# A change to a kernel

A Trainium2 kernel in raw Bass. Each change is traced through the code before it is run; then its result is given, and at the end why.

## The inputs

From the reference program:

~~~python
D_MODEL = 2048
BATCH = 1
SEQ = 256
DEPTH = 1
DEC_BATCH = 8
DEC_SEQ = 8
PAST_LEN = 256
PAGE_SIZE = 128
HEAD_DIM = 128
NSA_HEADS = 8
NSA_KV_HEADS = 2
NSA_GROUP = NSA_HEADS // NSA_KV_HEADS
CMP_LEN = 32
CMP_STRIDE = 16
SEL_BLOCK = 64
SEL_TOP_N = 16
WINDOW = 512
FORCE_BONUS = 1.0e4
MOBA_HEADS = 4
MOBA_BLOCK = 256
MOBA_TOP_K = 3
MEM_HEADS = 4
N_MEM = 256
NSA_Q_BLOCK = 64
MOBA_Q_BLOCK = 32
NSA_WIDTH = NSA_HEADS * HEAD_DIM
NSA_KV_WIDTH = NSA_KV_HEADS * HEAD_DIM
MOBA_WIDTH = MOBA_HEADS * HEAD_DIM
MEM_WIDTH = MEM_HEADS * HEAD_DIM
N_BRANCH = 3
IN_SPLITS = (NSA_WIDTH, 2 * NSA_KV_WIDTH, 2 * NSA_KV_WIDTH, 2 * NSA_KV_WIDTH, 3 * NSA_HEADS, NSA_WIDTH,
             MOBA_WIDTH, 2 * MOBA_WIDTH, MOBA_WIDTH, MEM_WIDTH, MEM_WIDTH, N_BRANCH * D_MODEL)
IN_WIDTH = sum(IN_SPLITS)
RMS_EPS = 1e-6
NEG_INF = -1e30
kernel_name = 'hybrid_nsa_moba_memory_step'
_drawn_inputs = setup_inputs
def setup_inputs(seed: int = 0) -> dict:
    key = jax.random.key(seed)
    ks = jax.random.split(key, 24)
    f32 = jnp.float32
    n_pages = PAST_LEN // PAGE_SIZE
    n_pool = (5 * DEC_BATCH * n_pages + 3) // 4
    win_rows = min(WINDOW, PAST_LEN)
    def nrm(k, shape, scale):
        return jax.random.normal(k, shape, f32) * scale
    page_table = jax.random.permutation(ks[0], n_pool)[:DEC_BATCH * n_pages].reshape(DEC_BATCH, n_pages).astype(jnp.int32)
    return {
        'x_prompt': nrm(ks[1], (BATCH, SEQ, D_MODEL), 1.0),
        'x_sample': nrm(ks[2], (DEC_BATCH, DEC_SEQ, D_MODEL), 1.0),
        'cache_cmp_kv': nrm(ks[3], (DEPTH, n_pool, PAGE_SIZE, 2, NSA_KV_HEADS, HEAD_DIM), 1.0),
        'cache_sel_kv': nrm(ks[4], (DEPTH, n_pool, PAGE_SIZE, 2, NSA_KV_HEADS, HEAD_DIM), 1.0),
        'cache_moba_kv': nrm(ks[5], (DEPTH, n_pool, PAGE_SIZE, 2, MOBA_HEADS, HEAD_DIM), 1.0),
        'cache_win_kv': nrm(ks[6], (DEPTH, DEC_BATCH, win_rows, 2, NSA_KV_HEADS, HEAD_DIM), 1.0),
        'cache_mem_kv': nrm(ks[7], (DEPTH, DEC_BATCH, N_MEM, 2, MEM_HEADS, HEAD_DIM), 1.0),
        'page_table': page_table,
        'mem_prompt': nrm(ks[8], (BATCH, N_MEM, D_MODEL), 1.0),
        'norm_g': 1.0 + nrm(ks[9], (DEPTH, D_MODEL), 0.1),
        'w_in': nrm(ks[10], (DEPTH, D_MODEL, IN_WIDTH), D_MODEL ** -0.5),
        'phi_pos': nrm(ks[11], (DEPTH, 2, CMP_LEN, HEAD_DIM), 0.1),
        'phi_w1': nrm(ks[12], (DEPTH, 2, CMP_LEN, HEAD_DIM, HEAD_DIM), (CMP_LEN * HEAD_DIM) ** -0.5),
        'phi_w2': nrm(ks[13], (DEPTH, 2, HEAD_DIM, HEAD_DIM), HEAD_DIM ** -0.5),
        'mem_norm_g': 1.0 + nrm(ks[14], (DEPTH, D_MODEL), 0.1),
        'w_mem_kv': nrm(ks[15], (DEPTH, D_MODEL, 2 * MEM_WIDTH), D_MODEL ** -0.5),
        'w_br_nsa': nrm(ks[16], (DEPTH, NSA_WIDTH, D_MODEL), NSA_WIDTH ** -0.5),
        'w_br_moba': nrm(ks[17], (DEPTH, MOBA_WIDTH, D_MODEL), MOBA_WIDTH ** -0.5),
        'w_br_mem': nrm(ks[18], (DEPTH, MEM_WIDTH, D_MODEL), MEM_WIDTH ** -0.5),
        'w_out': nrm(ks[19], (DEPTH, D_MODEL, D_MODEL), D_MODEL ** -0.5),
        'final_norm_g': 1.0 + nrm(ks[20], (D_MODEL,), 0.1),
    }
def setup_inputs(seed=0):
    import zlib
    import numpy as np
    out = dict(_drawn_inputs(seed))
    spreads = {}
    factors = {'phi_pos': 5.805}
    for name, (base, spread) in spreads.items():
        noise = np.random.default_rng([zlib.crc32(name.encode()), seed]).standard_normal(out[name].shape)
        drawn = base * np.exp(spread * noise) if base else spread * noise
        out[name] = jnp.asarray(drawn.astype(out[name].dtype))
    for name, factor in factors.items():
        out[name] = (out[name] * factor).astype(out[name].dtype)
    return out
~~~

## The kernel

This version passes the check below. Parts that the changes do not touch are left out, as marked.

~~~python
import numpy as np
import concourse.bass as bass
from concourse import mybir
from contextlib import ExitStack
P = 128
D_MODEL, SEQ, DEC_BATCH, DEC_SEQ, PAST, PAGE = 2048, 256, 8, 8, 256, 128
HD, NSA_H, GROUPS, MOBA_H, MEM_H, N_MEM = 128, 8, 2, 4, 4, 256
REP = NSA_H // GROUPS
CMP_LEN, CMP_STRIDE = 32, 16
N_CMP = SEQ // CMP_STRIDE - 1
EPS = 1e-6
NEG = -1e30
# ... lines 13 to 15 left out
HEADS = NSA_H + MOBA_H + MEM_H
# ... lines 17 to 22 left out
NG = 3 * NSA_H
# ... lines 24 to 54 left out
def build(nc, A):
    ctx = ExitStack()
    with ctx:
# ... lines 58 to 82 left out
        vis_cmp = fixed("vis_cmp", [P, 2, NSA_H])
# ... lines 84 to 199 left out
        (s_ready, vc_rdy, max_rdy, exp_done, p_ready, pt_ready, pt_copied, o_ready, o_copied, z_rdy, z_tanh, z_done, g0_rdy,
         smp_saved, pt_win_copied) = [sem(n) for n in ("s_ready vc_rdy max_rdy exp_done p_ready pt_ready pt_copied o_ready "
# ... lines 202 to 228 left out
        def _(sp):
# ... lines 230 to 296 left out
            for i in range(NSA_H):
                weight_tile(1, J_Z + i + 1)
                if i == NSA_H - 1:
                    sp.wait_ge(o_ready, NSA_H)
# ... lines 301 to 304 left out
                if i == NSA_H - 2:
                    sp.wait_ge(s_ready, 3 * NSA_H)
# ... lines 307 to 309 left out
                if i == NSA_H - 1:
# ... lines 311 to 328 left out
        def _(pool):
# ... lines 330 to 343 left out
            for k in range(3):
                for h in range(NSA_H):
# ... lines 346 to 375 left out
            pool.wait_ge(s_ready, 3 * NSA_H)
            for b in range(DEC_BATCH):
# ... lines 378 to 382 left out
                nc.gpsimd.tensor_copy(qb_pad[:, :, 0:DEC_SEQ], q_smp[:, b, NSA_H:HEADS, :]).then_inc(b_staged, 1)
                if b == 0:
                    pool.wait_ge(o_ready, NSA_H)
# ... lines 386 to 405 left out
        def _(act):
# ... lines 407 to 564 left out
            for i in range(NSA_H):
# ... lines 566 to 568 left out
                act.wait_ge(o_ready, i + 1)
                nc.scalar.activation(o_t[:, i, 0:SEQ], OB[:, 0:SEQ], ACT.Copy)
                nc.scalar.activation(o_t[:, i + NSA_H, 0:SEQ], OB[:, SEQ:2 * SEQ], ACT.Copy).then_inc(o_copied, 1)
                if i + 1 < NSA_H:
# ... lines 573 to 580 left out
            for b in range(DEC_BATCH):
# ... lines 582 to 586 left out
                nc.scalar.activation(o_t[:, NSA_H:HEADS, SEQ + b * DEC_SEQ:SEQ + (b + 1) * DEC_SEQ],
# ... lines 588 to 632 left out
        def _(dve):
# ... lines 634 to 760 left out
                    split_lo(u, k + (J_MEM + 3))
            for k in range(2):
                for u in range(2):
                    dve.wait_ge(mm_done[u], J_CMP + k + 2)
                    ch.link(nc.vector.tensor_tensor(kv_t[:, 2 * k + u, :], W[u][:, 0:TOK], inv[:], ALU.mult))
                    dve.sem_inc(w_free[u], 1)
                    rows = kv_t[:, 2 * k + u, 0:SEQ].rearrange("p (g n s) -> p g s n", g=PAGES, s=CMP_STRIDE)
                    nc.vector.tensor_copy(cmp_t[:, k, 2 * DEC_BATCH + u, :].rearrange("p (g s n) -> p g s n", g=PAGES, s=CMP_STRIDE),
                                          rows).then_inc(own_cmp, 1)
                    split_lo(u, J_CMP + k + 1)
            ch.settle()
            def query_tile(u, j, slot):
                dve.wait_ge(mm_done[u], j + 2)
                nc.vector.scalar_tensor_tensor(slot, W[u][:, 0:TOK], SCALE, inv[:], ALU.mult, ALU.mult).then_inc(w_free[u], 1)
                split_lo(u, j + 1)
            def cmp_low(c, q0, q1, count, half=None):
                src, high, dst = raw_blocks(c, q0, q1, half), high_blocks(q0, q1, half), low_blocks(c, q0, q1, half)
                dve.wait_ge(c_hi_rdy, count)
                nc.vector.tensor_tensor(dst, src, high.bitcast(f32), ALU.subtract).then_inc(c_lo_rdy, 1)
            with dve.Fori(0, J_PHI - J_Q - 2) as k:
                for u in range(2):
                    query_tile(u, k + J_Q, one(q_t, k * 2 + u))
            cmp_low(0, 0, 2 * FIRST_SEQS, 1)
            for u in range(2):
                query_tile(u, J_PHI - 2, q_t[:, 8 + u, :])
            cmp_low(0, 2 * FIRST_SEQS, 2 * SEQS + 1, 2)
            for u in range(2):
                query_tile(u, J_PHI - 1, q_t[:, 10 + u, :])
            def hidden_in(c):
                first, second = ((S0, P0), (S1, P1))[c]
                rows = hx[:, c, 0:270].rearrange("p (q n) -> p q n", n=N_CMP)
                ch.link(nc.vector.tensor_copy(st[:, c:c + 1], first[:, 288:289]))
                ch.link(nc.vector.tensor_scalar_add(rows, first[:, 0:288].rearrange("p (q n) -> p q n", n=CMP_STRIDE)[:, :, 0:N_CMP], st[:, c:c + 1]))
                ch.link(nc.vector.tensor_copy(st[:, c:c + 1], second[:, 289:290]))
                nc.vector.scalar_tensor_tensor(rows, second[:, 0:288].rearrange("p (q n) -> p q n", n=CMP_STRIDE)[:, :, 1:CMP_STRIDE],
                                               st[:, c:c + 1], rows, ALU.add, ALU.add).then_inc(hid_x, 1)
            def hidden_out(c):
                dve.wait_ge(hid_e, c + 1)
                ch.link(nc.vector.tensor_scalar(he[:, c, 0:270], he[:, c, 0:270], 0.5, 0.5, ALU.mult, ALU.add))
                nc.vector.tensor_tensor(hid[:, c, :], hx[:, c, 0:270], he[:, c, 0:270], ALU.mult).then_inc(hid_rdy, 1)
            for k in range(4):
                query_tile(0, J_PHI + k, q_t[:, 12 + k, :])
                if k == 1:
                    cmp_low(1, 0, 2 * SEQS + 1, 3, 0)
                dve.wait_ge(mm_done[1], J_PHI + k + 2)
                dve.sem_inc(w_free[1], 1)
                if k % 2 == 1:
                    hidden_in(k // 2)
                if k < 3:
                    split_lo(1, J_PHI + k + 1)
                if k == 1:
                    cmp_low(1, 0, 2 * SEQS + 1, 4, 1)
                if k % 2 == 1:
                    hidden_out(k // 2)
            for n in range(4):
                dve.wait_ge(v_hi_rdy, n + 1)
                nc.vector.tensor_tensor(w_lo[:, 1, 4 * n:4 * n + 4], raw[:, 1, 4 * n:4 * n + 4], w_hi[:, 1, 4 * n:4 * n + 4].bitcast(f32),
                                        ALU.subtract).then_inc(v_lo_rdy, 1)
            dve.wait_ge(v_lo_rdy, 4)
            dve.sem_inc(lo_ready[1], 1)
            dve.wait_ge(kc_done, 1)
            nc.vector.tensor_copy(kc[:].rearrange("p s n -> p (s n)"), S2[:, 0:270]).then_inc(kc_rdy, 1)
            dve.wait_ge(kv_out, 32)
            dve.wait_ge(smp_saved, 2)
            for g in range(GROUPS):
                own = S2[:, (2 * DEC_BATCH + g) * N_CMP:(2 * DEC_BATCH + g + 1) * N_CMP]
                nc.vector.tensor_copy(kv_t[:, 3 + g, TOK - N_CMP:TOK], own)
                nc.vector.tensor_copy(kv_t[:, 4 + g, SEQ:SEQ + N_CMP], own).then_inc(kc_rdy, 1)
            def prompt_softmax(i):
                slope = slopes[:, i:i + 1]
                slope_x = slopes[:, i + NSA_H:i + NSA_H + 1]
                dve.wait_ge(s_ready, i * 3 + 1)
                nc.vector.tensor_tensor(p_c[:, 0, 0:N_CMP], S0[:, 0:N_CMP], mask_cmp[:, 0, 0:N_CMP], ALU.add)
                ch.link(nc.vector.tensor_tensor(p_c[:, 1, 0:N_CMP], S0[:, 384 + N_CMP:384 + 2 * N_CMP], mask_cmp[:, 1, 0:N_CMP], ALU.add))
                nc.vector.reduce_max(nmx[:, 0:2], p_c[:, :, 0:N_CMP], AX, negate=True).then_inc(max_rdy, 1)
                ch.link(nc.vector.scalar_tensor_tensor(p_sel[:], dist[:, 128:512], slope, S0[:, N_CMP:384 + N_CMP], ALU.mult, ALU.add))
                nc.vector.reduce_max(nmx[:, 2:3], p_sel[:, 0:128], AX, negate=True)
                nc.vector.reduce_max(nmx[:, 3:4], p_sel[:, 128:384], AX, negate=True).then_inc(max_rdy, 1)
                dve.wait_ge(s_ready, i * 3 + 2)
                ch.link(nc.vector.scalar_tensor_tensor(p_win[:], dist[:, 128:512], slope, S1[:, 0:384], ALU.mult, ALU.add))
# ... lines 841 to 846 stand in the diff
                    ch.link(nc.vector.scalar_tensor_tensor(p_x[:].rearrange("p q n -> p (q n)")[:, 0:384],
                                                           dist[:, 128:512], slope_x, S2[:, 0:384], ALU.mult, ALU.add))
                    nc.vector.reduce_max(nmx[:, 6:7], cross_rows(i, 0), AX, negate=True)
                    nc.vector.reduce_max(nmx[:, 7:8], cross_rows(i, 1), AX, negate=True).then_inc(max_rdy, 1)
                else:
                    ch.link(nc.vector.scalar_tensor_tensor(p_x[:].rearrange("p q n -> p (q n)"),
                                                           dist[:], slope_x, S2[:],
                                                           ALU.mult, ALU.add))
                    nc.vector.reduce_max(nmx[:, 6:8], p_x[:], AX, negate=True).then_inc(max_rdy, 1)
                dve.wait_ge(exp_done, i * 8 + 6)
                ch.link(nc.vector.reciprocal(rsc[:, 0:6], sums[:, 0:6]))
                def scale_p(p, n, q, br):
                    return nc.vector.tensor_scalar(p, p, rsc[:, n:n + 1], gate_rows[:, q, i * 3 + br:i * 3 + br + 1],
                                                   ALU.mult, ALU.mult)
                scale_p(p_c[:, 0, 0:N_CMP], 0, 0, 0)
                scale_p(p_c[:, 1, 0:N_CMP], 1, 1, 0)
                scale_p(p_sel[:, 0:128], 2, 0, 1)
                scale_p(p_sel[:, 128:384], 3, 1, 1).then_inc(p_ready, 1)
                scale_p(p_win[:, 0:128], 4, 0, 2)
                scale_p(p_win[:, 128:384], 5, 1, 2).then_inc(p_ready, 1)
                dve.wait_ge(exp_done, i * 8 + 8)
                ch.link(nc.vector.reciprocal(rsc[:, 6:8], sums[:, 6:8]))
                nc.vector.tensor_scalar_mul(cross_rows(i, 0), cross_rows(i, 0), rsc[:, 6:7])
                nc.vector.tensor_scalar_mul(cross_rows(i, 1), cross_rows(i, 1), rsc[:, 7:8]).then_inc(p_ready, 1)
            def sample_softmax(b):
                dve.wait_ge(bs_ready, b * 3 + 1)
                nc.vector.reduce_max(nmx[0:64, 1:2], S0[0:64, 272:272 + N_CMP], AX, negate=True)
                ch.link(nc.vector.tensor_tensor_reduce(out=pb_nsa[:, 0:KEYS_S], in0=S0[:, 0:KEYS_S], in1=bias_nsa[:], scale=1.0,
                                                       scalar=NEG, op0=ALU.add, op1=ALU.max, accum_out=st[:, 2:3]))
                nc.vector.tensor_scalar_mul(nmx[:, 0:1], st[:, 2:3], -1.0).then_inc(bmax_rdy, 1)
                dve.wait_ge(bs_ready, b * 3 + 2)
                ch.link(nc.vector.tensor_tensor_reduce(out=pb_moba[:, 0:KEYS_S], in0=S1[:, 0:KEYS_S], in1=bias_moba[:], scale=1.0,
                                                       scalar=NEG, op0=ALU.add, op1=ALU.max, accum_out=st[:, 3:4]))
                nc.vector.tensor_scalar_mul(nmx[:, 2:3], st[:, 3:4], -1.0).then_inc(bmax_rdy, 1)
                dve.wait_ge(bs_ready, b * 3 + 3)
                if b == 0:
                    dve.wait_ge(new_zero, 1)
                nc.vector.tensor_copy(vs_new[32:32 + N_CMP, 0:2 * P], S2[32:32 + N_CMP, 256:512]).then_inc(bvc_rdy, 1)
                nc.vector.reduce_max(nmx[:, 3:4], S2[:, 0:N_MEM], AX, negate=True).then_inc(bmax_rdy, 1)
                dve.wait_ge(bexp_done, b * 4 + 2)
                nc.vector.reciprocal(rsc[:, 0:1], sums[:, 0:1])
                ch.link(nc.vector.reciprocal(rsc[0:64, 1:2], sums[0:64, 1:2]))
                nc.vector.tensor_scalar(pb_nsa[:, 0:KEYS_S], pb_nsa[:, 0:KEYS_S], rsc[:, 0:1], gate_smp[:, b:b + 1], ALU.mult, ALU.mult)
                nc.vector.tensor_scalar(pb_nsa[0:64, 288:288 + N_CMP], pb_nsa[0:64, 288:288 + N_CMP], rsc[0:64, 1:2], gate_smpc[:, b:b + 1],
                                        ALU.mult, ALU.mult).then_inc(bp_ready, 1)
                dve.wait_ge(bexp_done, b * 4 + 4)
                nc.vector.reciprocal(rsc[:, 2:3], sums[:, 2:3])
                ch.link(nc.vector.reciprocal(rsc[:, 3:4], sums[:, 3:4]))
                nc.vector.tensor_scalar_mul(pb_moba[:, 0:KEYS_S], pb_moba[:, 0:KEYS_S], rsc[:, 2:3]).then_inc(bp_ready, 1)
                nc.vector.tensor_scalar_mul(pb_mem[:], pb_mem[:], rsc[:, 3:4]).then_inc(bp_ready, 1)
            with dve.Fori(0, 3) as k:
                for u in range(2):
                    value_tile(u, k + J_V, k + 2, TOK, inv)
            dve.wait_ge(kv_out, 32)
            dve.wait_ge(hid_rdy, 2)
            nc.vector.memset(vc_g[:], 0.0).then_inc(pc_zero, 1)
            nc.vector.memset(p_c[:], 0.0).then_inc(pc_zero, 1)
            dve.wait_ge(pc_zero, 2)
            prompt_softmax(0)
            for u in range(2):
                value_tile(u, J_V + 3, 5, TOK, inv)
            for u in range(2):
                dve.wait_ge(v_out[u], 16 * 7)
            def z_scaled(u, i):
                dve.wait_ge(mm_done[u], i + (J_Z + 2))
                ch.link(nc.vector.tensor_tensor(z_t[:, i * 2 + u, :], W[u][:, 0:TOK], inv[:], ALU.mult))
                dve.sem_inc(w_free[u], 1)
                dve.sem_inc(z_rdy, 1)
                split_lo(u, i + (J_Z + 1))
            def z_gated(u, i):
                slot = z_t[:, i * 2 + u, :]
                dve.wait_ge(z_tanh, i * 2 + (u + 1))
                nc.vector.scalar_tensor_tensor(slot, z_tmp[:], 1.0, slot, ALU.add, ALU.mult).then_inc(z_done, 1)
            for i in range(NSA_H):
                dve.wait_ge(pt_ready, i * 3 + 1)
                nc.vector.tensor_copy(pt_ab[:, 0, :], P0[:]).then_inc(pt_copied, 1)
                dve.wait_ge(pt_ready, i * 3 + 3)
                cols = 384 if i < MOBA_H else 512
                nc.vector.tensor_copy(pt_x[:].rearrange("p n q -> p (n q)")[:, 0:cols], S2[:, 0:cols]).then_inc(pt_copied, 1)
                z_scaled(0, i)
                if i + 1 < NSA_H:
# ... lines 928 to 942 left out
            for b in range(DEC_BATCH):
# ... lines 944 to 957 left out
                nc.vector.tensor_tensor(o_t[:, 0:NSA_H, SEQ + b * DEC_SEQ:SEQ + (b + 1) * DEC_SEQ],
# ... lines 959 to 973 left out
            dve.wait_ge(o_copied, NSA_H)
# ... lines 975 to 1080 left out
        def _(pe):
# ... lines 1082 to 1208 left out
            def prompt_scores(i):
                g = i // REP
                flat = kv_t[:].rearrange("p a c -> p (a c)")
                k0 = (g + 4) * TOK
                c0 = N_CMP + P
                nc.tensor.matmul(S0[:, 0:c0], q_t[:, i, 0:P], flat[:, k0 - N_CMP:k0 + P], start=True, stop=True)
                nc.tensor.matmul(S0[:, c0:c0 + SEQ + N_CMP], q_t[:, i, P:SEQ], flat[:, k0:k0 + SEQ + N_CMP],
                                 start=True, stop=True).then_inc(s_ready, 1)
                nc.tensor.matmul(S1[:, 0:128], q_t[:, i, 0:P], kv_t[:, g + 6, 0:P], start=True, stop=True)
                mm = nc.tensor.matmul(S1[:, 128:384], q_t[:, i, P:SEQ], kv_t[:, g + 6, 0:SEQ], start=True, stop=True)
                if i % REP == 0:
                    mm = nc.tensor.matmul(S1[0:N_CMP, 384:512], hid[:, 1, (2 * DEC_BATCH + g) * N_CMP:(2 * DEC_BATCH + g + 1) * N_CMP],
                                          w_phi2[:, 1, :], start=True, stop=True)
                mm.then_inc(s_ready, 1)
                c1 = P if i < MOBA_H else SEQ
                if i >= MOBA_H:
                    nc.tensor.matmul(S2[:, 0:P], q_t[:, i + NSA_H, 0:P], kv_t[:, i + 8, P:SEQ], start=True, stop=True)
                nc.tensor.matmul(S2[:, c1 - P:c1], q_t[:, i + NSA_H, 0:P], kv_t[:, i + 8, 0:P], start=True, stop=True)
                nc.tensor.matmul(S2[:, c1:c1 + SEQ], q_t[:, i + NSA_H, P:SEQ], kv_t[:, i + 8, 0:SEQ],
                                 start=True, stop=True).then_inc(s_ready, 1)
# ... lines 1229 to 1248 left out
            def prompt_values(i):
                g = i // REP
                pe.wait_ge(pt_copied, i * 2 + 2)
# ... lines 1252 to 1267 left out
                else:
                    for kb in range(2):
                        mm = nc.tensor.matmul(OB[:, SEQ:2 * SEQ], v_rows[:, kb, (i + 4) * P:(i + 5) * P], pt_x[:, kb, :],
                                              start=(kb == 0), stop=(kb == 1))
                mm.then_inc(o_ready, 1)
            def sample_scores(b):
                pe.wait_ge(b_staged, b * 3 + 3)
                pe.wait_ge(kt_in, b * 96 + 96)
                for g in range(GROUPS):
                    nc.tensor.matmul(S0[32 * g:32 * g + 32, 272:272 + N_CMP], q_smp[:, b, REP * g:REP * g + REP, :].rearrange("p h t -> p (h t)"),
                                     kc[:, b * 2 + g, :], start=True, stop=True)
                for n in range(4):
                    g = n % 2
                    mm = nc.tensor.matmul(S0[32 * n:32 * n + 32, 0:KEYS_S], q_smp[:, b, REP * g:REP * g + REP, :].rearrange("p h t -> p (h t)"), kt_nsa[:, n, :],
                                          start=True, stop=True)
                mm.then_inc(bs_ready, 1)
                for h in range(MOBA_H):
                    mm = nc.tensor.matmul(S1[32 * h:32 * h + 32, 0:KEYS_S], qb_pad[:, h, :], kt_moba[:, h, :], start=True, stop=True)
                mm.then_inc(bs_ready, 1)
                for g in range(GROUPS):
                    h0 = (b * 2 + g) * N_CMP
                    nc.tensor.matmul(S2[32:32 + N_CMP, 256 + g * P:256 + (g + 1) * P], hid[:, 1, h0:h0 + N_CMP], w_phi2[:, 1, :],
                                     start=True, stop=True)
                for h in range(MEM_H):
                    mm = nc.tensor.matmul(S2[32 * h:32 * h + 32, 0:N_MEM], qb_pad[:, MOBA_H + h, :], kt_mem[:, h, :], start=True, stop=True)
                mm.then_inc(bs_ready, 1)
            def sample_turn(b):
                for n, (bk, p) in enumerate(((P0, pb_nsa), (P1, pb_moba), (S2, pb_mem))):
                    pe.wait_ge(bp_ready, b * 3 + (n + 1))
                    for m in range(3 if n < 2 else 2):
                        mm = nc.tensor.transpose(bk[:, m * P:(m + 1) * P], p[:, m * P:(m + 1) * P], ident[:])
                    mm.then_inc(bpt_ready, 1)
            def sample_values(b):
                pe.wait_ge(bpt_copied, b * 3 + 3)
                pe.wait_ge(vs_in, b * 112 + 112)
                pe.wait_ge(bvc_rdy, b + 1)
                if b == 0:
                    pe.wait_ge(o_copied, NSA_H)
                pe.wait_ge(bo_copied, 3 * b)
                for m in range(3):
                    for n in range(4):
                        vs = (vs_sel, vs_win)[n // 2]
                        r = slice(32 * n, 32 * n + 32)
                        if m < 2:
                            nc.tensor.matmul(OB[r, 0:P], ptb[0][:, m, r], vs[:, m, n % 2 * P:n % 2 * P + P], start=(m == 0), stop=False)
                        else:
                            nc.tensor.matmul(OB[r, 0:P], ptb[0][:, 2, r], vs_new[:, n * P:(n + 1) * P], start=False, stop=True)
                for m in range(3):
                    for n in range(4):
                        r = slice(32 * n, 32 * n + 32)
                        if m < 2:
                            nc.tensor.matmul(OB[r, P:2 * P], ptb[1][:, m, r], vs_moba[:, m, n * P:(n + 1) * P], start=(m == 0), stop=False)
                        else:
                            nc.tensor.matmul(OB[r, P:2 * P], ptb[1][:, 2, r], vs_new[:, (4 + n) * P:(5 + n) * P], start=False, stop=True)
                for m in range(2):
                    for n in range(4):
                        r = slice(32 * n, 32 * n + 32)
                        mm = nc.tensor.matmul(OB[r, 2 * P:3 * P], ptb_mem[:, m, r], vs_mem[:, m, n * P:(n + 1) * P],
                                              start=(m == 0), stop=(m == 1))
                mm.then_inc(brow_ready, 1)
            def sample_columns(b):
                pe.wait_ge(brow_copied, b + 1)
                for m in range(3):
                    mm = nc.tensor.transpose(OB[:, m * P:(m + 1) * P], o_rows[:, m, :], ident[:])
                mm.then_inc(bo_ready, 1)
            first_value_pair()
            with pe.Fori(1, 3) as k:
                value_pair(k)
            pe.wait_ge(kc_rdy, 3)
            prompt_scores(0)
            value_pair(3)
            for i in range(NSA_H):
                if i == 0:
                    part(0, J_Z, h_hi, h_lo, TOK, range(0, 3))
                    turn_pair(3)
                    part(0, J_Z, h_hi, h_lo, TOK, range(3, 9))
                    prompt_turn(0)
                    part(0, J_Z, h_hi, h_lo, TOK, range(9, KB))
                else:
                    part(0, i + J_Z, h_hi, h_lo, TOK, PART_A)
# ... lines 1348 to 1357 stand in the diff
            for b in range(DEC_BATCH):
                part(0, b + J_G0, h_hi, h_lo, TOK, PART_A)
                sample_turn(b)
                part(0, b + J_G0, h_hi, h_lo, TOK, PART_B)
                part(0, b + J_G0, h_hi, h_lo, TOK, PART_C)
                sample_values(b)
                if b + 1 < DEC_BATCH:
                    sample_scores(b + 1)
                part(1, b + J_G0, h_hi, h_lo, TOK, PART_A)
                sample_columns(b)
                part(1, b + J_G0, h_hi, h_lo, TOK, PART_B)
                part(1, b + J_G0, h_hi, h_lo, TOK, PART_C)
            for k in range(KB // 2):
                for br in range(2):
                    for u in range(2):
                        part(u, k * 3 + (J_MRG + br), h_hi, h_lo, TOK, ALL)
                for u in range(2):
                    banks = ((S0, S1, S2), (P0, P1, OB))[u]
                    j = k * 3 + (J_MRG + 2)
                    for bk, h0, h1 in ((banks[0], 0, 8), (banks[1], 8, 12), (banks[2], 12, 16)):
                        if k == 0 and u == 0:
                            for h in range(h0, h1, 2):
                                pe.wait_ge(oz_lo_rdy, h + 2)
                                part(u, j, oz_hi, oz_lo, TOK, range(h, h + 2), bk, h0, h1 - 1)
                        else:
                            part(u, j, oz_hi, oz_lo, TOK, range(h0, h1), bk, h0, h1 - 1)
            pe.wait_ge(mrg_lo_rdy, KB)
            part(0, J_OUT, mrg_hi, mrg_lo, TOK, range(0, KB - 1))
            pe.wait_ge(mrg_lo_rdy, KB + 1)
            part(0, J_OUT, mrg_hi, mrg_lo, TOK, range(KB - 1, KB))
            part(1, J_OUT, mrg_hi, mrg_lo, TOK, ALL)
            with pe.Fori(1, KB // 2 - 1) as k:
                for u in range(2):
                    part(u, k + J_OUT, mrg_hi, mrg_lo, TOK, ALL)
            def half_part(u, h, kbs):
                out = ((P0, P1), (S2, OB))[h][u][:, 0:TOK].rearrange("p (n c) -> p n c", n=2)
                for kb in kbs:
                    mm = nc.tensor.matmul(out, w_hi[:, u, kb, :], mrg_both[:, :, kb, h * HALF:(h + 1) * HALF], start=(kb == 0), stop=(kb == KB - 1))
                if kbs[-1] == KB - 1:
                    mm.then_inc(y_half, 1)
            def low_part(u):
                for kb in ALL:
                    mm = nc.tensor.matmul(W[u][:, 0:TOK], w_lo[:, u, kb, :], mrg_hi[:, kb, :], start=(kb == 0), stop=(kb == KB - 1))
                mm.then_inc(y_half, 1)
            firsts = (0, HALF - P)
            def factor_products(h):
                for n, (c0, c1) in enumerate(((0, P), (P, HALF))):
                    pe.wait_ge(y_turned, 2 * h + n + 1)
                    mm = nc.tensor.matmul((S1, P0)[h][:, c0:c1], ones[:], y_diag[:, n, P - (c1 - c0):P], start=True, stop=True)
                mm.then_inc(y_inv, 1)
            for u in range(2):
                pe.wait_ge(hi_ready[u], J_END)
                pe.wait_ge(w_free[u], J_END)
                half_part(u, 0, ALL)
                pe.wait_ge(lo_ready[u], J_END + 1)
                low_part(u)
            half_part(0, 1, range(0, 10))
            pe.wait_ge(y_pres, 1)
            for n, first in enumerate(firsts):
                mm = nc.tensor.matmul(S0[:, n:n + 1], y_sum[:, 0, first:first + P], ones[:, 0:1], start=True, stop=True, skip_group_check=True)
            mm.then_inc(y_ssd, 1)
            half_part(0, 1, range(10, KB))
            half_part(1, 1, range(0, 9))
            factor_products(0)
            half_part(1, 1, range(9, KB))
            pe.wait_ge(y_v, 1)
            pe.wait_ge(y_pres, 2)
            for n, first in enumerate(firsts):
                nc.tensor.matmul(S0[:, 256 + n:257 + n], y_sum[:, 1, first:first + P], ones[:, 0:1], start=(n == 0), stop=False, skip_group_check=True)
            pe.wait_ge(y_pres, 3)
            for n, first in enumerate(firsts):
                mm = nc.tensor.matmul(S0[:, 256 + n:257 + n], y_last[:, 3, first:first + P], ones[:, 0:1], start=False, stop=True, skip_group_check=True)
            mm.then_inc(y_ssd, 1)
            factor_products(1)
def kernel(**inputs):
    import concourse.bacc as bacc
    from concourse.bass_utils import run_bass_kernel_spmd
    a = {k: np.asarray(v) for k, v in inputs.items()}
    n_pool = a["cache_sel_kv"].shape[1]
    def tiles(m, c0, n):
# ... lines 1438 to 1463 left out
    vis = np.repeat(seen.any(1).astype(np.float32).reshape(2, P).T[:, :, None], NSA_H, 2)
    s_nsa = 2.0 ** (-8.0 * np.arange(1, NSA_H + 1) / NSA_H)
# ... lines 1466 to 1523 left out
~~~

## The check

Each version is built for the chip and then run in the instruction-level simulator with its race detector on. The run must end, and the outputs must be finite and agree with the reference within bounds. A version can fail by a data race, a semaphore race, a deadlock, NaN or inf, wrong values, a read of memory that it has not written, or a refusal by the build. The simulator fills memory that was never written with NaN and refuses most reads of bytes that still belong to an earlier tile.

## Change 1, to the kernel above

~~~diff
--- before.py
+++ after.py
@@ -841,6 +841,8 @@
                 nc.vector.reduce_max(nmx[:, 4:5], p_win[:, 0:128], AX, negate=True)
                 nc.vector.reduce_max(nmx[:, 5:6], p_win[:, 128:384], AX, negate=True).then_inc(max_rdy, 1)
                 if i % REP == 0:
+                    if i:
+                        dve.wait_ge(o_ready, i)
                     nc.vector.tensor_copy(vc_g[0:N_CMP, :], S1[0:N_CMP, 384:512]).then_inc(vc_rdy, 1)
                 dve.wait_ge(s_ready, i * 3 + 3)
                 if i < MOBA_H:
@@ -1348,10 +1350,11 @@
                     prompt_turn(i)
                     part(0, i + J_Z, h_hi, h_lo, TOK, PART_B)
                     part(0, i + J_Z, h_hi, h_lo, TOK, PART_C)
+                if i + 1 < NSA_H:
+                    pe.wait_ge(pt_copied, i * 2 + 2)
+                    prompt_scores(i + 1)
                 prompt_values(i)
-                if i + 1 < NSA_H:
-                    prompt_scores(i + 1)
-                else:
+                if i + 1 == NSA_H:
                     pe.wait_ge(bias_in, 32)
                     sample_scores(0)
                 part(1, i + J_Z, h_hi, h_lo, TOK, ALL)
~~~

### Trace

1. The diff, hunk by hunk.
   - DVE, `prompt_softmax`: for nonzero `i` with `i % REP == 0`, `dve.wait_ge(o_ready, i)` now precedes the copy from S1 into `vc_g`.
   - PE loop: `pe.wait_ge(pt_copied, i * 2 + 2)` and `prompt_scores(i + 1)` now precede `prompt_values(i)`. Banks S0, S1, S2 are written earlier relative to OB; `s_ready` rises before `o_ready`.
   - PE tail: `else` becomes `if i + 1 == NSA_H`, still after `prompt_values(7)`.

2. Calls by hand. At i=0 PE turns head 0, waits `pt_copied` 2, scores head 1 (`s_ready` 4..6), then values head 0 (`o_ready` 1). At i=3 it waits 8, scores head 4 (13..15), then values head 3 (`o_ready` 4). At i=6 it waits 14, scores head 7 (22..24), then values head 6 (7). At i=7 there is no next head: values give 8, then `sample_scores(0)`. Every head is scored once.

3. Does scoring the next head overwrite live S0 or S1? DVE reads S0 and S1 into `p_c`, `p_sel`, `p_win`, and its `vc_g` copy comes before the later `p_ready` increments. The following `dve.wait_ge(exp_done, ...)` and the scaling feed those increments. The turn's body is left out; it must transpose the scaled tiles, so it follows these reads. DVE is strict FIFO.

4. S2 is a turn destination: DVE copies `S2[:, 0:cols]` into `pt_x` and increments `pt_copied`. Two increments per head make 2i+2 after that copy: 2, 8, 14 for i=0, 3, 6. The added wait closes the write-after-read and the bank collision. P0's copy is also covered.

5. What of the window transposes, copied under `pt_win_copied`, which the new wait omits? If they sat in S0 or S1, scoring could overwrite them. The lines naming their bank are left out. `pt_ab[:, 0, :]` comes from P0, and `sample_turn` uses P0, P1, S2, which points to P1 for the window. `prompt_scores` does not touch P1. The printed lines show no conflict, though this remains the unseen part.

6. Which operands of `prompt_values(i)` can change early, now that `s_ready` for i+1 no longer implies its completion? `pt_ab[:, 0, :]` and `pt_x` are next written after `pt_ready` of head i+1, whose turn PE issues after `prompt_values(i)`; matmuls complete in program order. `v_rows` is not written by the softmax. `vc_g` is the exposed one: it is rewritten only at head 4, inside `prompt_softmax(4)`.

7. Is the `vc_g` threshold right? At i=4 the wait is `o_ready >= 4`. Increments 1..4 come from values 0..3, attached to the last matmul of each. Thus the last group-0 reader has finished. At i=0 there is no earlier reader, and the memset is already awaited through `pc_zero`. A threshold of 3 would have failed; 4 suffices. Only in-order PE matmuls increment it, so no alternate increment meets the wait.

8. Could that wait form a cycle? DVE reaches it after copying head 3's turns (`pt_copied` 8) and `z_scaled(0, 3)`. PE has issued scores 4 and goes to values 3, whose printed wait is the same 8. `vc_rdy` for group 0 is already 1. ACT's OB copy waits `o_ready, i + 1` before its section for i+1, so ACT does not need the new `vc_g` for it. OB reuse needs only the copy of head 2. `part(1, ...)` follows values on PE and need not precede it. No cycle appears.

9. The `pt_copied` wait itself is needed by `prompt_values(i)` already, and its producers wait on `pt_ready` from the preceding turn. At i=0 this turn is in the `i == 0` branch, also before the wait. It closes.

10. SP and Pool wait `s_ready` 24, which formerly implied values 6. Most of the guarded destinations are left out. Both also have an `o_ready, NSA_H` wait printed for a later stage, and values 7 never preceded `s_ready` 24 even before; its shared buffers `pt_ab`, `pt_x`, `vc_g` were thus already live beyond it. Only a head-6-only slice of `v_rows` could be newly exposed, and no printed line shows that.

11. The sample tail: `sample_scores(0)` follows values 7, whose `pt_copied` 16 wait protects S2. Pool's staging after b = 0 needs `o_ready` 8, which is issued first. OB and the S banks differ, so ACT reading OB does not collide with new scores. No operand shape changes.

12. Weighing: the riskiest new access is the `vc_g` rewrite at head 4 against values 3, closed by `dve.wait_ge(o_ready, i)`; next is S2, closed by the added wait. The residual doubt lies in the window turn's bank and the loads behind `s_ready` 24. The forecast is a pass.

Verdict before the run: it passes the check (chance of passing: 85 in 100).

### Result

The version passed the check.

## Why change 1 passed

A near version failed with a data race:

~~~text
RaceCondition: Single-core race (core 0)
WRITE(vc_g_109) without proper synchronization with prior op READ(vc_g_109) which is PE instruction #2679, but this WRITE is only synchronized with PE instructions through #2671.
Prior Instruction I-6710 :  PE Matmult out=[dt.float32@bank7_set:[[512, 128], [1, 256]]] in=[dt.float32@pt_ab_107_set+384:[[1024, 128], [512, 2], [1, 128]], dt.float32@vc_g_109_set:[[128, 128], [1, 128]]] start_tensor_calc=False stop_tensor_calc=True tile_size=(128, 128) tile_position=(0, 0) 
Current Instruction I-3268 : DVE TensorCopy out=[dt.float32@vc_g_109_set:[[128, 15], [1, 128]]] in=[dt.float32@bank3_set+384:[[512, 15], [1, 128]]]  update:S[vc_rdy]++1
~~~

From that version to this one:

~~~diff
--- before.py
+++ after.py
@@ -842,4 +842,6 @@
                 nc.vector.reduce_max(nmx[:, 5:6], p_win[:, 128:384], AX, negate=True).then_inc(max_rdy, 1)
                 if i % REP == 0:
+                    if i:
+                        dve.wait_ge(o_ready, i)
                     nc.vector.tensor_copy(vc_g[0:N_CMP, :], S1[0:N_CMP, 384:512]).then_inc(vc_rdy, 1)
                 dve.wait_ge(s_ready, i * 3 + 3)
~~~

The most exposed buffer is `vc_g`. It is rewritten once after head 0, in `prompt_softmax(4)`, since `i % REP == 0` with REP 4 selects heads 0 and 4.

In the kernel before the change `prompt_values(3)` came before `prompt_scores(4)` on PE. The wait `s_ready, i * 3 + 2` (14) therefore also covered every group 0 read of `vc_g`, since matmuls complete in program order (PSUM page). The change issues `prompt_scores(4)` first, so 14 can be reached while `prompt_values(3)` is still to run.

The near version lacks `dve.wait_ge(o_ready, i)`. Its message pairs PE #2679, a matmul reading `vc_g_109` and writing bank7, with DVE I-3268, the copy that increments `vc_rdy`. That write is ordered with PE only through #2671, likely the matmul that brings `s_ready` to 14. With the wait, `o_ready` 4 comes from the last matmul of `prompt_values(3)`, so the reader is finished.

The other hazard is S2, where the turned head is read into `pt_x`. The new `pe.wait_ge(pt_copied, i * 2 + 2)` stands ahead of the scores and keeps them off S2 until DVE has copied it.

The deciding rule, that a write needs ordering after an earlier read on another engine, comes from the message.

The trace in hindsight. The forecast was right. Steps 6 and 7 decided it: `vc_g` is the one operand exposed, and at head 4 the threshold 4 covers values 0 to 3. The counts hold: `pt_copied` 2, 8, 14, 16; `s_ready` 13 to 15 for head 4 and 24 for head 7; `o_ready` 8 last.

Step 3 rested on the unseen turn body, step 5 on the window turn's bank, step 8 on where DVE calls the next softmax and step 10 on what SP and Pool guard with `s_ready` 24. The pass shows that the simulator found no race or deadlock at any of these; it settles nothing about the chip.

To carry over. When a producer's work is moved ahead of a reader on the same engine, list every buffer whose reuse relied on the producer's semaphore also implying that the reader was done, and check that each is still covered by a wait with the right count or by other order after the reader.
